# A change to a kernel

A Trainium2 kernel in raw Bass. Each change is traced through the code before it is run; then its result is given, and at the end why.

## The inputs

From the reference program:

~~~python
D_MODEL = 1024
BATCH = 1
SEQ = 2048
DEPTH = 2
MIX_WIDTH = D_MODEL
BRANCH = MIX_WIDTH // 2
GLA_HEADS = 4
GLA_DK = BRANCH // 2 // GLA_HEADS
GLA_DV = BRANCH // GLA_HEADS
GLA_RANK = 16
GLA_TAU = 16.0
GLA_CHUNK = 64
SGU_GROUPS = 4
SGU_CHUNK = 128
SGU_CH = BRANCH // SGU_GROUPS
RET_HEADS = 4
RET_DK = BRANCH // 2 // RET_HEADS
RET_DV = BRANCH // RET_HEADS
RET_CHUNK = 128
ROPE_BASE = 10000.0
POOL_WINDOWS = (2, 4, 8, 16)
POOL_CH = BRANCH // len(POOL_WINDOWS)
DN_ALPHA = (2 * DEPTH) ** 0.25
DN_BETA = (8 * DEPTH) ** -0.25
LN_EPS = 1e-5
EVEN_SIZES = (GLA_HEADS * GLA_DK, GLA_HEADS * GLA_DK, BRANCH, BRANCH, GLA_RANK,
              BRANCH, BRANCH, BRANCH)
ODD_SIZES = (RET_HEADS * RET_DK, RET_HEADS * RET_DK, BRANCH, BRANCH,
             BRANCH, BRANCH)
DEPTH_2 = 1
H_A = 4
DK_A = 128
DV_A = 128
W_A = H_A * DV_A
CONV_W = 4
CHUNK = 64
H_B = 4
R_KV = 128
DV_B = 128
W_B = H_B * DV_B
H_IDX = 8
D_IDX = 64
TOPK_MAX = 256
Q_BLOCK = 128
N_BUCKETS = 32
def setup_inputs(seed=0):
    out = dict(first_inputs(seed))
    for name, value in second_inputs(seed + 1).items():
        if name != "x":
            out[name + "_2"] = value
    return out
def setup_inputs(seed=0):
    import zlib
    import numpy as np
    out = dict(_drawn_inputs(seed))
    spreads = {}
    factors = {'l0_w_a2': 3.321,
     'l0_b_a': 7.945,
     'l0_gla_norm_g': 3.48,
     'l0_sgu_ln_g': 8.0,
     'l0_sgu_ln_b': 8.0,
     'l0_b_s': 5.332,
     'l1_ret_norm_g': 3.554,
     'l1_pool_scale': 7.653,
     'b_ada_2': 4.463,
     'g_gdn_2': 14.971,
     'g_kv_2': 8.0,
     'rel_bias_2': 5.045,
     'g_post_2': 3.889}
    for name, (base, spread) in spreads.items():
        noise = np.random.default_rng([zlib.crc32(name.encode()), seed]).standard_normal(out[name].shape)
        drawn = base * np.exp(spread * noise) if base else spread * noise
        out[name] = __import__('jax').numpy.asarray(drawn.astype(out[name].dtype))
    for name, factor in factors.items():
        out[name] = (out[name] * factor).astype(out[name].dtype)
    return out
~~~

## The kernel

This version passes the check below. Parts that the changes do not touch are left out, as marked.

~~~python
import math
from contextlib import ExitStack
import numpy as np
import concourse.bass as bass
from concourse import mybir
F32 = mybir.dt.float32
BF16 = mybir.dt.bfloat16
I32 = mybir.dt.int32
ALU = mybir.AluOpType
ACT = mybir.ActivationFunctionType
AX = mybir.AxisListType
P = 128
# ... lines 13 to 313 left out
        S = sb("S", [P, 2, P])
# ... lines 315 to 792 left out
        S = sb("S", [P, 2, P])
# ... lines 794 to 1281 left out
def delta_layer(nc, x, mod, conv_w, a_log, dt_bias, g_gdn, g_post, consts, gate_row,
# ... lines 1283 to 1285 left out
    with ExitStack() as ctx:
# ... lines 1287 to 1346 left out
        S = sb("S", [P, 4, P])
# ... lines 1348 to 1438 left out
        def _(pe):
# ... lines 1440 to 1452 left out
            def project(i, n, halves=(0, 1)):
                c, t = (n // 4, n % 4) if n < 12 else (3 + (n - 12) // 2, n % 2)
                if t == 0 and 0 in halves:
                    if c < 2:
                        pe.wait_ge(*hT_ready.upto(i))
                    else:
                        pe.wait_ge(*proj_ready.upto(i, c - 1))
                if c < 3:
                    for k in range(4 * halves[0], 4 * halves[-1] + 4):
                        m = pe.matmul(bank[c % 2][:, t * P:(t + 1) * P], W_in[:, k, (4 * c + t) * P:(4 * c + t + 1) * P],
                                      hT[:, k * P:(k + 1) * P], start=(k == 0), stop=(k == KT - 1))
                else:
                    a = QKV + (c - 3) * ZH
                    for k in range(4 * t + 2 * halves[0], 4 * t + 2 * halves[-1] + 2):
                        m = pe.matmul(bank[c % 2][:, 0:ZH], hT[:, k * P:(k + 1) * P], W_in[:, k, a:a + ZH],
                                      start=(k == 0), stop=(k == KT - 1))
                if t == (3 if c < 3 else 1) and 1 in halves:
                    m.then_inc(*proj_made.inc())
# ... lines 1471 to 1506 left out
            for n in range(16):
                if n % 4 == 0:
                    pe.wait_ge(*own.weights(n // 4))
                project(0, n)
# ... lines 1511 to 1513 left out
            for n in range(16):
                if n in stages:
                    stages[n](0)
                project(1, n)
# ... lines 1518 to 1528 left out
            def body(b):
# ... lines 1530 to 1536 left out
                def fill_half():
                    if pieces and not b.last2:
                        project(b.i + 2, pieces[0], (0,))
                        pieces[0] = pieces[0], (1,)
                def fill(n=1):
                    for _ in range(n):
# ... lines 1543 to 1545 left out
                        if not b.last2:
                            project(b.i + 2, *(piece if isinstance(piece, tuple) else (piece,)))
# ... lines 1548 to 1631 left out
        def _(act):
# ... lines 1633 to 1652 left out
            def project(i, p, c):
                act.wait_ge(*proj_made.upto(i, c + 1))
                if c < 3:
                    act.activation(cv[:, p, 4 * c:4 * c + 4, 3:P + 3], by_head[c % 2], ACT.Copy).then_inc(*proj_ready.inc())
                else:
                    act.activation(zba[:, p, (c - 3) * ZH:(c - 2) * ZH], bank[c % 2][:, 0:ZH], ACT.Copy).then_inc(*proj_ready.inc())
# ... lines 1659 to 1722 left out
            for n in range(5):
                project(0, 0, n)
# ... lines 1725 to 1731 left out
            project(1, 1, 0)
            decays(0)
            project(1, 1, 1)
            square_qk(0)
            project(1, 1, 2)
            root_qk(0)
            copy_qT(0)
            project(1, 1, 3)
            project(1, 1, 4)
            o.end_block()
            def body(b):
# ... lines 1743 to 1749 left out
                for s in range(5):
# ... lines 1751 to 1764 left out
                    if s == 2:
                        if not b.last:
                            decay_sums(j, q)
                        if not b.last2:
                            project(b.i + 2, p, 0)
                    if s == 3 and not b.last:
                        silu_step(j, 0)
                    if s == 4:
# ... lines 1773 to 1775 left out
                        if not b.last2:
                            project(b.i + 2, p, 1)
# ... lines 1778 to 1784 left out
                if not b.last2:
                    project(b.i + 2, p, 2)
# ... lines 1787 to 1801 left out
                if not b.last2:
                    project(b.i + 2, p, 3)
                    project(b.i + 2, p, 4)
# ... lines 1805 to 1944 left out
                    nxt.normalise(dve, 0)
                dve.wait_ge(*osq_ready.upto(i))
                dve.tensor_reduce(so[:], osq[:], AX.X, ALU.add).then_inc(*so_ready.inc())
                if not b.last:
                    sums_qk(j)
                dve.wait_ge(*ro_ready.upto(i))
                dve.wait_ge(*gz_ready.upto(i))
                dve.wait_ge(oa_stored.sem, 16 * i + 1)
                for h in range(4):
                    dve.scalar_tensor_tensor(oa[:, h * P:(h + 1) * P], by_head[7][:, h, :], ro[:, h:h + 1], gz[:, h, :],
                                             ALU.mult, ALU.mult).then_inc(*(oa_ready if h == 3 else o).inc())
                if not b.last:
                    for stage in (normalise_qk, copy_kT, mask_products):
                        stage(j)
                else:
                    for n in range(2):
                        dve.wait_ge(*nxt.bias_made.upto(0, n + 1))
                        dve.tensor_copy(nxt.bias[:, 2 * n:2 * n + 2, :].rearrange("p h c -> p (h c)"), bank[(6, 4)[n]][:])\
                           .then_inc(*nxt.bias_ready.inc())
                o.end_block()
            over_pipeline(dve, body)
        @block.gpsimd
        def _(pool):
            o = Order(pool, orders["pool"])
            pool.wait_ge(*shift_ready.upto(0))
            def shift_h(i):
                pool.wait_ge(*hs_ready.upto(i))
                pool.tensor_tensor(hb[:], hb[:], shift_row[:], ALU.add).then_inc(*h_ready.inc())
            def spread_g(i):
                pool.wait_ge(loaded.sem, NSMALL)
                pool.wait_ge(*g_ready.upto(i))
                pool.tensor_tensor(gU[:], over_heads(seg[:, 0, :], 4), spread(g[:], P), ALU.mult).then_inc(*gU_ready.inc())
            def decay_keys(i, p):
                pool.wait_ge(*qkn_ready.upto(i))
                pool.tensor_tensor(kbg[:], kn[:], spread(bg[:], P), ALU.mult).then_inc(*o.inc())
                pool.tensor_tensor(kg[:], kn[:], spread(egc[:, p, 0:4], P), ALU.mult).then_inc(*kg_ready.inc())
            def decay_q(i):
                pool.wait_ge(*qT_ready.upto(i))
                pool.tensor_tensor(qgT[:], qT[:], eG[:], ALU.mult).then_inc(*qg_ready.inc())
            shift_h(0)
            shift_h(1)
            spread_g(0)
            shift_h(2)
            decay_keys(0, 0)
            decay_q(0)
            o.end_block()
            def body(b):
                i, j, p = b.i, b.i + 1, b.p
                pool.wait_ge(*L_ready.upto(i))
                for s in range(5):
                    if s >= 2:
                        pool.wait_ge(*X_made.upto(i, s - 1))
                    pool.tensor_tensor((Lm, Lm2)[s % 2][:], L[:], over_heads(lev[:, s + 1, :], 4), ALU.mult)\
                        .then_inc(*Lm_ready.inc())
                    if s == 1 and not b.last:
                        spread_g(j)
                pool.wait_ge(*zsig_ready.upto(i))
                pool.tensor_tensor(sgz[:], sgz[:], z[:, p, :], ALU.mult).then_inc(*o.inc())
                o.settle()
                pool.tensor_tensor(gz[:], sgz[:].rearrange("p (h t) -> p h t", h=4), over_heads(gdn_row[:], 4), ALU.mult)\
                    .then_inc(*gz_ready.inc())
                if not b.last3:
                    shift_h(b.i + 3)
                if not b.last:
                    decay_keys(j, b.q)
                    decay_q(j)
                if b.last2:
                    nxt.keep_rows(pool, i - BLOCKS + 2)
                o.end_block()
            over_pipeline(pool, body)
IDX_HEADS, IDX_DIM = 8, 64
O_QB, O_CKV, O_IW, O_Z, O_IQ, O_IK = 0, 512, 640, 648, 1160, 1672
S_QB, S_CKV, S_Z, S_IQ, S_IK, S_IW = (DELTA_W + n for n in (0, 512, 640, 1152, 1664, 1728))
SPARSE_W = 1800
SPARSE_PARTS = [[(O_IQ, S_IQ, 512)], [(O_CKV, S_CKV, 128), (O_IK, S_IK, 64), (O_IK + 64, S_IK, 64), (O_IW, S_IW, 8)],
                [(O_QB, S_QB, 512)], [(O_Z, S_Z, 512)]]
TOPK = 256
N_BUCKETS = 32
WIDE = 512
ROUNDS = 14
EARLY_MIX = 6
HELD = BLOCKS - 3
FIRST_TOPK = TOPK // P
SHARES = ((1, 2), (2, 2), (2, 2), (3, 0))
FAR = 1e30
def mix_goal(n, scores):
    return min(2 * KT, EARLY_MIX - (EARLY_MIX - 2 * KT) * n // mixed_by(scores))
def mixed_by(scores):
    return 2 * (7 * scores // 16)
class Varied(Signal):
    def __init__(self, sem, counts):
        self.sem, self.counts, self.first = sem, counts, 0
    def upto(self, i, k=None):
        return self.sem, sum(self.counts[:i]) + (self.counts[i] if k is None else k)
class SparseIn:
    def __init__(self, sem, arena, ahead, h_first, rows, g_kv, rel_bias, consts, bias, late, bias_scratch):
        flip_d, late_d, onehot_d = consts
        self.ahead, self.W_in, self.h_first = ahead, ahead.W_in, h_first
        self.hT, self.second, self.bias, self.late, self.scratch = h_first.hT, rows[:, 0, :], bias, late, bias_scratch
        beside = Carve(arena, KT * SPARSE_W)
        self.ikT, self.ckvT, self.ckvr = beside(SEQ), beside(SEQ), beside(BLOCKS, P)
        self.qbT = beside(8, P).rearrange("p (n h) t -> p n h t", n=2)
        self.z, self.catT, self.sgz = beside(2, 512), beside(D), beside(512)
        self.ckv, self.csq, self.cn, self.kv_row = (beside(P) for _ in range(4))
        self.iw, self.css, self.crs = beside(IDX_HEADS), beside(1), beside(1)
        self.sources = (late_d, row(g_kv), onehot_d, flip_d, rel_bias, row(rel_bias[N_BUCKETS - 1], N_BUCKETS))
        made = [3 if i < FIRST_TOPK else 4 for i in range(BLOCKS)]
        self.proj_made, self.proj_ready = Varied(sem("s_proj_made"), made), Varied(sem("s_proj_ready"), made)
        self.crs_ready, self.cn_ready, self.ckvr_ready, self.cT_made, self.cT_ready = (
            Signal(sem("s_" + n)) for n in ("crs", "cn", "ckvr", "cT_made", "cT"))
        self.h1_in, self.tables_in, self.skew_in, self.vec_stored = (
            Signal(sem("s_" + n)) for n in ("h1_in", "tables_in", "skew_in", "vec_stored"))
        self.rb_ready, self.vec_made, self.vec_ready = (Signal(sem("s_" + n)) for n in ("rb", "vec_made", "vec"))
        self.bias_made, self.bias_ready = Signal(sem("s_bias_made"), 2), Signal(sem("s_bias"), 2)
    def borrow(self, a, b):
        self.skew, self.flip = a[:, 0:D], b[:, 0:P]
        self.onehot, self.vec = b[0:N_BUCKETS, P:P + 384], b[0:4, 512:896]
        self.rb, self.rb31 = b[0:N_BUCKETS, 896:900], b[0:N_BUCKETS, 900:904]
    def load_tables(self, eng):
        places = (self.late[:], self.kv_row, self.onehot, self.flip, self.rb, self.rb31)
        for dst, src in zip(places, self.sources):
            eng.dma_start(dst, src).then_inc(self.tables_in.sem, 16)
    def tables(self):
        return self.tables_in.sem, 16 * len(self.sources)
    def load_skew(self, eng):
        eng.wait_ge(*self.vec_ready.upto(0))
        eng.dma_start(self.scratch, self.vec).then_inc(self.vec_stored.sem, 16)
        eng.wait_ge(self.vec_stored.sem, 16)
        for h in range(4):
            src = self.scratch[h]
            src = bass.AP(src.tensor, src.offset, [[1, P], [1, 2 * P]])
            eng.dma_start(self.skew[:, h * 2 * P:(h + 1) * 2 * P], src).then_inc(self.skew_in.sem, 16)
    def made(self, i, c):
        return c + 1 if i >= FIRST_TOPK else c
    def product(self, pe, banks, i, c, tiles):
        out_, source = banks[c % 2], self.second if i == 1 else self.hT
        if 0 in tiles:
            if self.made(i, c) == 1:
                if i == 1:
                    pe.wait_ge(self.h1_in.sem, 16)
                else:
                    pe.wait_ge(self.h_first.h_in.sem, 16 * max(i, 1))
            if i == 0 or (i, c) == (FIRST_TOPK, 0):
                pe.wait_ge(*self.ahead.weights(c))
            if (i, c) == (1, 1):
                pe.wait_ge(*self.proj_ready.upto(0))
            else:
                sem, n = self.proj_ready.upto(i, self.made(i, c))
                if n > 2:
                    pe.wait_ge(sem, n - 2)
        for t in tiles:
            if c == 3:
                for k in (2 * t, 2 * t + 1):
                    m = pe.matmul(out_[:], source[:, k * P:(k + 1) * P], self.W_in[:, k, O_Z:O_Z + 512],
                                  start=(k == 0), stop=(k == KT - 1))
            elif c == 1 and t == 1:
                for k in range(KT):
                    m = pe.matmul(out_[:, P:2 * P + IDX_HEADS], source[:, k * P:(k + 1) * P],
                                  self.W_in[:, k, O_CKV:O_CKV + P + IDX_HEADS], start=(k == 0), stop=(k == KT - 1))
            else:
                a = (O_IQ, O_IK, O_QB)[c] + t * P
                for k in range(KT):
                    m = pe.matmul(out_[:, t * P:(t + 1) * P], self.W_in[:, k, a:a + P], source[:, k * P:(k + 1) * P],
                                  start=(k == 0), stop=(k == KT - 1))
        if tiles[-1] == (1 if c == 1 else 3):
            m.then_inc(*self.proj_made.inc())
    def turn_latent(self, pe, to, i, ident):
# ... lines 2112 to 2155 left out
def sparse_layer(nc, x, w_uv, w_out, consts, gate_row, oa_in, out, own, rows, ident):
    iota_d, halves_d = consts
    with ExitStack() as ctx:
# ... lines 2159 to 2254 left out
        def _(pe):
            def project(i, c, tiles=None):
                if i < BLOCKS:
                    own.product(pe, bank, i, c, tiles or range((4, 2, 4, 4)[c]))
# ... lines 2259 to 2270 left out
            for i in range(BLOCKS):
                n_pieces = pieces[i]
# ... lines 2273 to 2277 left out
                def logits(h, c):
# ... lines 2279 to 2281 left out
                    n = h * n_pieces + c
# ... lines 2283 to 2288 left out
                def transpose(h, c):
                    n = h * n_pieces + c
# ... lines 2291 to 2296 left out
                def values(h, c):
                    n = h * n_pieces + c
# ... lines 2299 to 2304 left out
                for c in range(n_pieces):
                    logits(0, c)
                for h in range(4):
                    if h == 0:
                        project(i + 2, 0, (0, 1, 2))
                        if i and i != HELD + 1:
                            pe.wait_ge(*mix_ready.upto(i - 1))
                    elif h == 1:
                        project(i + 2, 0, (3,))
                        project(i + 2, 1)
                    elif h == 2:
                        project(i + 2, 2, (0, 1))
                    else:
                        project(i + 2, 2, (2, 3))
                    lead = min(3, n_pieces) if i >= BLOCKS - 1 else 0
# ... lines 2320 to 2326 left out
                    for c in range(n_pieces):
                        if c + lead < n_pieces:
                            logits(h + 1, c + lead)
                        if c + 1 < n_pieces:
# ... lines 2331 to 2334 left out
                for half in range(2):
                    if half:
                        project(i + 2, 3, (0, 1))
# ... lines 2338 to 2344 left out
                        project(i + 2, 3, (2, 3))
# ... lines 2346 to 2358 left out
                            if FIRST_TOPK <= i + 1:
                                pe.wait_ge(*nbad_ready.upto(i + 1))
                        for m in (n, n + 1):
                            (a, w), h = score_order(i + 2)[m]
                            o = 64 * (h % 2)
                            pe.matmul(bank[IDX_BANKS[m % 4]][:, 0:w], iqT[o:o + 64, h // 2, :], ikT[o:o + 64, a:a + w],
                                      start=True, stop=True).then_inc(*idx_made.inc())
                if i == HELD:
                    pe.wait_ge(*catT_ready.upto(i))
                else:
                    mix(i, 0, EARLY_MIX)
                if FIRST_TOPK <= i + 1 < BLOCKS:
                    pe.wait_ge(*cT_ready.upto(min(i + 2, BLOCKS - 1)))
                    pe.wait_ge(*bad_ready.upto(i + 1))
                    pe.matmul(bank[4][0:1, 0:2], ones[:], bad[:], start=True, stop=True).then_inc(*nbad_made.inc())
                scores = scored[i + 2] if i + 2 < BLOCKS else 0
                mixed = 2 * KT if i == HELD else EARLY_MIX
                if scores:
                    pe.wait_ge(*proj_ready.upto(i + 2, 2))
                    for n in range(0, scores, 4):
                        score(n, n + 4)
                        then = mix_goal(n + 4, scores)
                        mix(i, mixed, then)
                        mixed = max(mixed, then)
                mix(i, mixed, 2 * KT)
        @block.scalar
        def _(act):
            o = Order(act, orders["act"])
            act.preload_act_table_set(TABLES)
            def project(i, c):
                if i < BLOCKS:
                    own.keep(act, o, bank, i, c, eps, iqT)
            def copy_ckvT(i):
                if i < BLOCKS:
                    own.copy_latent(act, bank[4], i)
            def search(j, turn, k):
                n = sum(a + b for a, b in SHARES[:turn]) + SHARES[turn][0] + k
                if k == 0:
                    act.wait_ge(*turn_act.upto(j, turn + 1))
                o.settle()
                act.activation(passed[:, 0:(j + 1) * P], acc[:, 0:(j + 1) * P], ACT.Sign, bias=nmid[:, 0:1],
                               accum_out=excess[:]).then_inc(*o.inc())
                o.settle()
                act.activation(above[:], excess[:], ACT.Sign, bias=few[:, 0:1]).then_inc(*o.inc())
                o.settle()
                act.activation(nmid[:], above[:], ACT.Identity, scale=nsteps[:, n + 1:n + 2], bias=nmid[:, 0:1])\
                   .then_inc(*(turn_dve if k + 1 == SHARES[turn][1] else o).inc())
            def root_rows(i, at):
                act.wait_ge(*y_made.upto(i))
                for half in range(2):
                    act.activation(squares[:, half * 512:(half + 1) * 512], bank[at + half][:], ACT.Square,
                                   accum_out=mss[:, half:half + 1]).then_inc(*(mss_ready if half else o).inc())
                act.wait_ge(*mss_ready.upto(i))
                act.activation(mss[:, 0:1], mss[:, 0:1], ACT.Identity, bias=mss[:, 1:2]).then_inc(*o.inc())
                o.settle()
                act.activation(mrs[:], mss[:, 0:1], ACT.Ln, bias=eps[:, 0:1], scale=1.0 / D).then_inc(*o.inc())
                o.settle()
                act.activation(mrs[:], mrs[:], ACT.Exp, scale=-0.5).then_inc(*mrs_ready.inc())
            act.wait_ge(*eps_ready.upto(0))
            act.wait_ge(*far_ready.upto(0))
            for i in range(BLOCKS):
                n_pieces = pieces[i]
                act.wait_ge(*proj_ready.upto(i))
                if i:
                    act.wait_ge(*gz_ready.upto(i - 1))
                act.activation(sgz[:], z[:, i % 2, :], ACT.Exp, scale=-1.0).then_inc(*o.inc())
                o.settle()
                act.activation(sgz[:], sgz[:], ACT.Ln, bias=1.0).then_inc(*o.inc())
                o.settle()
                act.activation(sgz[:], sgz[:], ACT.Exp, scale=-1.0).then_inc(*zsig_ready.inc())
                for h in range(4):
                    act.wait_ge(*mx_ready.upto(i, h + 1))
                    act.activation(Lg[:, h % 2, 0:(i + 1) * P], Lg[:, h % 2, 0:(i + 1) * P], ACT.Exp, bias=mx[:, h:h + 1],
                                   accum_out=psum_[:, h:h + 1]).then_inc(*exp_ready.inc())
                    if h == 3:
                        project(i + 2, 2)
                    for c, (a, w) in enumerate(key_chunks(i)):
                        n = h * n_pieces + c
                        act.wait_ge(*pt_made.upto(i, n + 1))
                        if n >= 4:
                            act.wait_ge(*pv_made.upto(i, n - 3))
                        act.activation(pT[:, n % 4, 0:w // P, :], by_head[6 + n % 2][:, 0:w // P, :], ACT.Copy)\
                           .then_inc(*pt_ready.inc())
                        if FIRST_TOPK <= i + 1 < BLOCKS and SHARES[h][1]:
                            if c == (n_pieces - 1 if h == 0 else (n_pieces - 1) // 2):
                                search(i + 1, h, 0)
                            if c == n_pieces - 1:
                                search(i + 1, h, 1)
                        if h == 1 and c == n_pieces - 1:
                            project(i + 2, 0)
                            project(i + 2, 1)
                if i == HELD + 1:
                    root_rows(i - 1, 0)
                act.wait_ge(*catT_made.upto(i, 1))
                act.activation(catT[:, 0:512], bank[2][:], ACT.Copy).then_inc(*catT_ready.inc())
                act.wait_ge(*pv_made.upto(i))
                act.activation(oT[:], by_head[5], ACT.Copy).then_inc(*oT_ready.inc())
                copy_ckvT(i + 2)
                act.wait_ge(*catT_made.upto(i))
                act.activation(catT[:, 512:1024], bank[3][:], ACT.Copy).then_inc(*catT_ready.inc())
                if FIRST_TOPK <= i + 1 < BLOCKS:
                    act.wait_ge(*chosen.upto(i + 1))
                    act.activation(selb[:, 0:(i + 2) * P], passed[:, 0:(i + 2) * P], ACT.Identity, scale=FAR, bias=far[:, 0:1])\
                       .then_inc(*selb_made.inc())
                project(i + 2, 3)
                def rectify(numbers):
                    for n in numbers:
                        w = score_order(i + 2)[n][0][1]
                        act.wait_ge(*idx_made.upto(i + 2, n + 1))
                        if n >= 4:
                            act.wait_ge(*relu_used.upto(i + 2, n - 3))
                        act.activation(relu[:, n % 4, 0:w], bank[IDX_BANKS[n % 4]][:, 0:w], ACT.Relu).then_inc(*relu_ready.inc())
                scores = scored[i + 2] if i + 2 < BLOCKS else 0
                rectify(range(scores))
                if i != HELD:
                    root_rows(i, 6)
                o.end_block()
        @block.vector
        def _(dve):
            o = Order(dve, orders["dve"])
            dve.memset(eps[:], RMS_EPS).then_inc(*eps_ready.inc())
            dve.memset(ones[:], 1.0).then_inc(*o.inc())
            dve.memset(far[:], -FAR).then_inc(*far_ready.inc())
            def normalise_ckv(i):
                if i < BLOCKS:
                    own.normalise(dve, i)
            dve.wait_ge(loaded.sem, NSMALL)
            def do(instruction):
                instruction.then_inc(*o.inc())
                o.settle()
            do(dve.tensor_copy(selb[:, 0:P], late[:]))
            dve.tensor_copy(lo[:], ones[:]).then_inc(*selb_ready.inc())
            o.end_block()
            def equal_scores(W):
                def step_(instruction, n):
                    instruction.then_inc(branch, 1)
                    dve.wait_ge(branch, n)
                step_(dve.tensor_scalar(work[:, 0:W], acc[:, 0:W], thr[:, 0:1], 0.0, ALU.is_equal, ALU.add, accum_out=equals[:]), 1)
                step_(dve.tensor_tensor(cnt[:], equals[:], cnt[:], ALU.subtract), 2)
                step_(dve.tensor_scalar(cnt[:], cnt[:], 1.0, float(TOPK), ALU.mult, ALU.add), 3)
                step_(dve.tensor_tensor_scan(other[:, 0:W], work[:, 0:W], work[:, 0:W], 0.0, ALU.add, ALU.max), 4)
                step_(dve.scalar_tensor_tensor(work[:, 0:W], other[:, 0:W], cnt[:, 0:1], work[:, 0:W], ALU.is_gt, ALU.mult), 5)
                step_(dve.scalar_tensor_tensor(selb[:, 0:W], work[:, 0:W], -FAR, selb[:, 0:W], ALU.mult, ALU.add), 6)
                dve.sem_clear(branch)
            def general(W):
                dve.tensor_copy(work[:, 0:W], acc[:, 0:W]).then_inc(branch, 1)
                dve.wait_ge(branch, 1)
                dve.sem_clear(branch)
                with dve.Fori(0, TOPK // 8):
                    dve.max(best[:], work[:, 0:W]).then_inc(branch, 1)
                    dve.wait_ge(branch, 1)
                    dve.match_replace(work[:, 0:W], best[:], work[:, 0:W], -3e38).then_inc(branch, 1)
                    dve.wait_ge(branch, 2)
                    dve.sem_clear(branch)
                dve.tensor_tensor(other[:, 0:W], work[:, 0:W], acc[:, 0:W], ALU.is_equal).then_inc(branch, 1)
                dve.wait_ge(branch, 1)
                dve.tensor_scalar_mul(selb[:, 0:W], other[:, 0:W], -FAR).then_inc(branch, 1)
                dve.wait_ge(branch, 2)
                dve.sem_clear(branch)
            def start_search(j):
                W = (j + 1) * P
                last = acc[:, j * P:W]
                do(dve.tensor_reduce(lo[:], acc[:, 0:TOPK], AX.X, ALU.min))
                do(dve.tensor_tensor(last, last, late[:], ALU.add))
                do(dve.tensor_reduce(hi[:], acc[:, 0:W], AX.X, ALU.max))
                do(dve.tensor_tensor(hi[:], hi[:], lo[:], ALU.subtract))
                dve.memset(few[:], W - 2 * TOPK + 1.5).then_inc(*o.inc())
                dve.tensor_scalar(nsteps[:], halves[:], hi[:, 0:1], -1.0, ALU.mult, ALU.mult).then_inc(*o.inc())
                do(dve.tensor_scalar(steps[:], halves[:], hi[:, 0:1], None, ALU.mult))
                do(dve.tensor_tensor(mid[:], lo[:], steps[:, 0:1], ALU.add))
            def search(j, turn):
                W = (j + 1) * P
                if turn:
                    dve.wait_ge(*turn_dve.upto(j, turn))
                    do(dve.tensor_scalar_mul(mid[:], nmid[:], -1.0))
                first = sum(a + b for a, b in SHARES[:turn])
                for n in range(first, first + SHARES[turn][0]):
# ... lines 2536 to 2541 left out
                if SHARES[turn][1]:
                    dve.tensor_scalar_mul(nmid[:], mid[:], -1.0).then_inc(*turn_act.inc())
            def set_aside(j):
                W = (j + 1) * P
                do(dve.tensor_scalar(passed[:, 0:W], acc[:, 0:W], hi[:, 0:1], 0.0, ALU.is_ge, ALU.add, accum_out=cnt[:]))
                do(dve.scalar_tensor_tensor(work[:, 0:W], passed[:, 0:W], -FAR, acc[:, 0:W], ALU.mult, ALU.add))
            def choose(j):
                W = (j + 1) * P
# ... lines 2550 to 2560 left out
            def check_chosen(j):
                W = (j + 1) * P
# ... lines 2563 to 2579 left out
            for i in range(BLOCKS):
                W, n_pieces, j = (i + 1) * P, pieces[i], i + 1
                searched = FIRST_TOPK <= j < BLOCKS
                for h in range(4):
                    lg = Lg[:, h % 2, 0:W]
                    if h >= 2:
                        dve.wait_ge(*pt_made.upto(i, (h - 1) * n_pieces))
                    for c, (a, w) in enumerate(key_chunks(i)):
                        n = h * n_pieces + c
# ... lines 2589 to 2591 left out
                    dve.wait_ge(*lg_read.upto(i, (h + 1) * n_pieces))
# ... lines 2593 to 2603 left out
                if searched:
                    dve.wait_ge(*pt_made.upto(i, 3 * n_pieces))
# ... lines 2606 to 2774 left out
~~~

## The check

Each version is built for the chip and then run in the instruction-level simulator with its race detector on. The run must end, and the outputs must be finite and agree with the reference within bounds. A version can fail by a data race, a semaphore race, a deadlock, NaN or inf, wrong values, a read of memory that it has not written, or a refusal by the build. The simulator fills memory that was never written with NaN and refuses most reads of bytes that still belong to an earlier tile.

## Change 1, to the kernel above

~~~diff
--- before.py
+++ after.py
@@ -2025,7 +2025,7 @@
 EARLY_MIX = 6
 HELD = BLOCKS - 3
 FIRST_TOPK = TOPK // P
-SHARES = ((1, 2), (2, 2), (2, 2), (3, 0))
+SHARES = ((1, 1), (3, 2), (2, 2), (3, 0))
 FAR = 1e30
 def mix_goal(n, scores):
     return min(2 * KT, EARLY_MIX - (EARLY_MIX - 2 * KT) * n // mixed_by(scores))
~~~

### Trace

1. The single hunk changes `SHARES` from `((1, 2), (2, 2), (2, 2), (3, 0))` to `((1, 1), (3, 2), (2, 2), (3, 0))`. Each pair gives the Vector and Scalar rounds of one turn. It touches `nmid`, `mid`, `passed`, `excess`, `above`, the `nsteps`/`steps` column indices, and the signals `turn_act` and `turn_dve`.

2. Does the total still match `ROUNDS = 14`? Old: 3+4+4+3 = 14. New: 2+5+4+3 = 14. Turn starts were 0, 3, 7, 11 and are now 0, 2, 7, 11. Vector's loop `for n in range(first, first + SHARES[turn][0])` now covers n = 0; 2, 3, 4; 7, 8; 11, 12, 13. Scalar is meant to cover 1; 5, 6; 9, 10. All 14 are covered once, so the table itself is consistent.

3. Does the Scalar caller follow the table? It does not loop over `SHARES[h][1]`. It only tests `and SHARES[h][1]`, then issues `search(i + 1, h, 0)` and, at `c == n_pieces - 1`, `search(i + 1, h, 1)`. For h = 0 the value 1 is truthy, so both calls are issued. Both fall at `c == n_pieces - 1`, back to back. Turn 0 therefore still runs two Scalar rounds.

4. Run by hand for i = 1, j = 2, the first searched block (`FIRST_TOPK` = 256 // 128 = 2). In turn 0, k = 0: n = 0 + 1 + 0 = 1. Scalar waits `turn_act.upto(2, 1)`, writes `passed`, `excess`, `above`, then `nmid` with scale `nsteps[:, 2:3]`. The final increment is chosen by `turn_dve if k + 1 == SHARES[turn][1] else o`. Since 1 == 1, it goes to `turn_dve`.

5. Then k = 1: n = 2. There is no `turn_act` wait, because `if k == 0` guards it. `o.settle()` follows, then an activation with `bias=nmid[:, 0:1]`. The last `nmid` write incremented `turn_dve`, not `o`. Is that same-engine read covered? Order's body is left out; by its use, `settle` follows increments taken from `o`, while `root_rows` waits explicitly on `mss_ready` for an increment outside it. The Trainium skill's VectorE page reports a ScalarE accumulator output read stale by the next op without a semaphore, so queue order gives no safe read-after-write. This is probably one unordered pair, though it leans on an unseen body.

6. The cross-engine side does not lean on it. After k = 0's `turn_dve` increment, Vector passes `dve.wait_ge(*turn_dve.upto(j, turn))` for turn 1 and executes `dve.tensor_scalar_mul(mid[:], nmid[:], -1.0)`, reading `nmid`. Meanwhile Scalar's k = 1 round ends with `act.activation(nmid[:], above[:], ACT.Identity, ...)`, writing `nmid`. Does anything order them? Within k = 1 Scalar waits only through its own `settle`. Its increment goes to `o`, as 2 != 1. Vector's wait is already met by k = 0. Scalar's next wait on Vector for this search is `turn_act.upto(j, 2)`, which comes after the write. The read and write of `nmid` are therefore unordered.

7. There is a second pair. Vector ends turn 1 with `dve.tensor_scalar_mul(nmid[:], mid[:], -1.0).then_inc(*turn_act.inc())`, also unordered against the stray Scalar write. Vector's own rounds (body left out) are not needed for this.

8. Could a count make it hang or clash instead? Per block, `turn_dve` still gets one increment in each of turns 0, 1, 2, and so does `turn_act`. In turn 0 the old order was one `nmid` increment on `o`, then one on `turn_dve`; the new order swaps them, with equal totals. So block totals hold, and no wait loses its increment.

9. Turns 1 and 2 keep Scalar share 2: k = 0 goes to `o` and k = 1 to `turn_dve`. n is 5, 6 and 9, 10, and `nsteps` columns reach 11. The stray round uses column 3. No index goes beyond those used before. Turn 3 has share 0 and is skipped.

10. A middle block, such as i = 7, has more pieces, but for h = 0 both calls still sit at the final piece. The last searched trip, i = BLOCKS - 2, repeats it. The fault is on every searched block.

11. Ranking: the unordered `nmid` accesses of steps 6 and 7 arise in the first searched block, on any schedule, since no semaphore edge exists. The surplus halving step could also disturb the threshold, but that would show only at the output comparison, later. The expected failure is the race detector reporting `nmid` in the turn-0 to turn-1 handover.

Verdict before the run: it fails with a data race (chance of passing: 3 in 100).

### Result

The version failed with a data race.

~~~text
RaceCondition: Single-core race (core 0)
READ(s_nmid) without proper synchronization with prior op WRITE(s_nmid) which is Activation instruction #1624, but this READ is only synchronized with Activation instructions through #1623.
Prior Instruction I-24378 : ACT Activation wait:S[s_order_act]>=4 out=[dt.float32@s_nmid_set:[[1, 128], [1, 1]]] in=[dt.float32@s_above_set:[[1, 128], [1, 1]], dt.float32@s_nmid_set:[[1, 128], [1, 1]], dt.float32@s_nsteps_set+2:[[15, 128], [1, 1]], 0] func=ActivationFunctionType.Identity  update:S[s_turn_dve]++1
Current Instruction I-24380 : ACT Activation wait:S[s_order_act]>=4 out=[dt.bfloat16@s_passed_set:[[2048, 128], [1, 384]], dt.float32@s_excess_set:[[1, 128], [1, 1]]] in=[dt.float32@s_acc_set:[[2048, 128], [1, 384]], dt.float32@s_nmid_set:[[1, 128], [1, 1]], 1, 0] func=ActivationFunctionType.Sign  update:S[s_order_act]++1
~~~

## Trying a fix

Step 5 found it: the prior write is round k = 0 of `search(2, 0, k)`, with `nsteps` column 2 and `s_turn_dve`; the current 384-wide Sign is the surplus k = 1. `s_order_act` >= 4 covers only #1623, not #1624. The caller must follow the share.

~~~diff
--- before.py
+++ after.py
@@ -2443,5 +2443,5 @@
                             if c == (n_pieces - 1 if h == 0 else (n_pieces - 1) // 2):
                                 search(i + 1, h, 0)
-                            if c == n_pieces - 1:
+                            if c == n_pieces - 1 and SHARES[h][1] > 1:
                                 search(i + 1, h, 1)
                         if h == 1 and c == n_pieces - 1:
~~~

Turn 0 now gives Scalar round 1 only, whose `nmid` write increments `turn_dve` last, so Vector's turn 1 starts after it and no stray write remains. Turns 1 and 2 keep both rounds, and all 14 rounds run once. Each turn still makes one handover each way. The left-out Vector round body and the `Order` bookkeeping, which sees three fewer increments per searched block than the failing version, are the remaining risk; it looks small. Chance of passing: 93 in 100.

The patched version passed the check.

The pass confirms that skipping Scalar's surplus turn-0 round cures the fault, and the diff adds no wait; the patched version was not run on a chip. Nothing of the change is given up. The forecast's "Each turn still makes one handover each way" is false: turn 3, with share 0, makes none. The guard handles shares up to 2; a share of 3 would still get two calls and never increment `turn_dve`.

## Why change 1 failed

The deciding rule comes from the check's message: a same-engine read needs its own synchronization with the write. The Trainium skill's VectorE page agrees, measuring a ScalarE accumulator output read stale as the next op's `scale` without a semaphore. A bias operand written by a plain activation is a close case, so harm on a chip is likely (not run).

Before the change, share 2 sent the first round's `nmid` increment to `o`, where the second round's opening `o.settle()` covered it.

The trace in hindsight. The forecast before the run was right. Steps 3 to 5 decided it, and the message settles step 5's doubt about `settle`.

Step 8, "no wait loses its increment", holds for totals, so nothing hangs, but it says nothing of cover: the second round's opening `o.settle()` no longer counts the first round's `nmid` increment. Step 11, "reporting `nmid` in the turn-0 to turn-1 handover", is false: the reported pair is two Scalar activations within turn 0.

Step 6, "The read and write of `nmid` are therefore unordered", overreached: Vector's call site of `search` is left out, so another wait could order that pair. Step 11, "since no semaphore edge exists", overreached in the same way. No run tested the pairs of steps 6 and 7 alone; their stray round is absent from the patched version, whose guard skips it.

To carry over. When a table of round counts changes, compare it with callers that hard-code the number of calls, and follow which semaphore each round's last write increments: a `settle` on one counter does not cover a write that increments another and comes after the last increment that the `settle` counts.
